# A change to a kernel

A Trainium2 kernel in Tile. Each change is traced through the code before it is run; then its result is given, and at the end why.

## The inputs

From the reference program:

~~~python
D_MODEL = 1024
BATCH = 1
SEQ = 512
DEPTH = 1
CTX_LEN = 256
GRID_W = 64
MIX_WIDTH = D_MODEL
FOURIER_WIDTH = MIX_WIDTH // 2
LRU_WIDTH = MIX_WIDTH // 2
FOURIER_HEADS = 8
FOURIER_HEAD_DIM = FOURIER_WIDTH // FOURIER_HEADS
LRU_HEADS = 8
LRU_HEAD_DIM = LRU_WIDTH // LRU_HEADS
IN_WIDTH = FOURIER_WIDTH + 2 * LRU_WIDTH
CONV_W = 4
LRU_C = 8.0
PEER_HEADS = 8
PEER_NKEYS = 128
PEER_EXPERTS = PEER_NKEYS * PEER_NKEYS
PEER_KEY_HALF = 128
PEER_TOPK = 16
PEER_CHUNK = 128
N_MOD = 6
EPS = 1e-6
kernel_name = 'hybrid_fnet_rglru_peer_block'
_drawn_inputs = setup_inputs
def setup_inputs(seed: int = 0) -> dict:
    key = jax.random.key(seed)
    ks = jax.random.split(key, 24)
    D = D_MODEL
    def nrm(k, shape, scale):
        return jax.random.normal(k, shape, jnp.float32) * scale
    u = jax.random.uniform(ks[14], (DEPTH, 2, LRU_WIDTH), jnp.float32, minval=0.9, maxval=0.999)
    a0 = u ** (1.0 / LRU_C)
    return {
        'x': nrm(ks[0], (BATCH, SEQ, D), 1.0),
        'c': nrm(ks[1], (BATCH, D), 1.0),
        'ctx': nrm(ks[2], (BATCH, CTX_LEN, D), 1.0),
        'c_ctx': nrm(ks[3], (D,), 1.0),
        'w_mod': nrm(ks[4], (DEPTH, D, N_MOD * D), 0.5 * D ** -0.5),
        'b_mod': nrm(ks[5], (DEPTH, N_MOD * D), 0.02),
        'norm1_g': 1.0 + nrm(ks[6], (DEPTH, D), 0.02),
        'w_in': nrm(ks[7], (DEPTH, D, IN_WIDTH), D ** -0.5),
        'conv_w': nrm(ks[8], (DEPTH, CONV_W, LRU_WIDTH), CONV_W ** -0.5),
        'conv_b': nrm(ks[9], (DEPTH, LRU_WIDTH), 0.02),
        'lru_w_a': nrm(ks[10], (DEPTH, 2, LRU_HEADS, LRU_HEAD_DIM, LRU_HEAD_DIM), LRU_HEAD_DIM ** -0.5),
        'lru_b_a': nrm(ks[11], (DEPTH, 2, LRU_WIDTH), 0.02),
        'lru_w_x': nrm(ks[12], (DEPTH, 2, LRU_HEADS, LRU_HEAD_DIM, LRU_HEAD_DIM), LRU_HEAD_DIM ** -0.5),
        'lru_b_x': nrm(ks[13], (DEPTH, 2, LRU_WIDTH), 0.02),
        'lru_lambda': jnp.log(a0) - jnp.log1p(-a0),
        'fourier_out_g': 1.0 + nrm(ks[15], (DEPTH, FOURIER_WIDTH), 0.02),
        'lru_out_g': 1.0 + nrm(ks[16], (DEPTH, LRU_WIDTH), 0.02),
        'w_out': nrm(ks[17], (DEPTH, MIX_WIDTH, D), MIX_WIDTH ** -0.5),
        'norm2_g': 1.0 + nrm(ks[18], (DEPTH, D), 0.02),
        'peer_w_q': nrm(ks[19], (DEPTH, D, PEER_HEADS * 2 * PEER_KEY_HALF), D ** -0.5),
        'peer_sub_keys': nrm(ks[20], (DEPTH, PEER_HEADS, 2, PEER_NKEYS, PEER_KEY_HALF), PEER_KEY_HALF ** -0.5),
        'peer_u': nrm(ks[21], (DEPTH, PEER_EXPERTS, D), D ** -0.5),
        'peer_v': nrm(ks[22], (DEPTH, PEER_EXPERTS, D), PEER_HEADS ** -0.5),
        'final_norm_g': 1.0 + nrm(ks[23], (D,), 0.02),
    }
def setup_inputs(seed=0):
    import zlib
    import numpy as np
    out = dict(_drawn_inputs(seed))
    spreads = {}
    factors = {'ctx': 3.404,
     'norm1_g': 7.05,
     'conv_b': 7.899,
     'lru_b_a': 27.992,
     'lru_b_x': 24.215,
     'fourier_out_g': 22.073,
     'lru_out_g': 53.708,
     'norm2_g': 28.134,
     'final_norm_g': 25.378}
    for name, (base, spread) in spreads.items():
        noise = np.random.default_rng([zlib.crc32(name.encode()), seed]).standard_normal(out[name].shape)
        drawn = base * np.exp(spread * noise) if base else spread * noise
        out[name] = __import__('jax').numpy.asarray(drawn.astype(out[name].dtype))
    for name, factor in factors.items():
        out[name] = (out[name] * factor).astype(out[name].dtype)
    return out
~~~

## The kernel

This version passes the check below. Parts that the changes do not touch are left out, as marked.

~~~python
import itertools
from contextlib import ExitStack
import numpy as np
import concourse.bass as bass
import concourse.tile as tile
from concourse import mybir
F32 = mybir.dt.float32
F32R = mybir.dt.float32r
F16 = mybir.dt.float16
U32 = mybir.dt.uint32
I32 = mybir.dt.int32
AF = mybir.ActivationFunctionType
ALU = mybir.AluOpType
P = 128
T = 512
C = 256
L = C + T
ND = 8
NB = 4
EPS = 1e-6
GSC = 8192.0
ROWLEN = [16, 8, 5, 4, 3, 2, 2, 2] + [1] * 8
START = [sum(ROWLEN[:r]) for r in range(16)]
NCAND = 50
TC = 16
TG = 128
TD = T - TG
NCH = TD // TC
# ... lines 29 to 42 stand in the diff
    V, S, G, PE = nc.vector, nc.scalar, nc.gpsimd, nc.tensor
    es = ExitStack()
    cpool = es.enter_context(tc.tile_pool(name="const", bufs=1))
    xpool = es.enter_context(tc.tile_pool(name="xres", bufs=1))
    raws = es.enter_context(tc.tile_pool(name="raw", bufs=2))
    wspl = es.enter_context(tc.tile_pool(name="wsplit", bufs=2))
    psum = es.enter_context(tc.tile_pool(name="psum", bufs=1, space=bass.MemoryType.PSUM))
    dpool = es.enter_context(tc.tile_pool(name="dram", bufs=1, space=bass.MemoryType.DRAM))
    def act(o, i, f, bias=None, scale=None, **kw):
        if bias is not None:
            kw["bias"] = bias
        if scale is not None:
            kw["scale"] = scale
        return S.activation(o, i, f, **kw)
    def after(ins, prev, why):
        if prev is not None:
            tc.add_manual_dep(ins, prev.name,
# ... lines 60 to 64 left out
    def in_order(first, engines):
        ins = traced()
        k = next(n for n in reversed(range(len(ins))) if ins[n] is first)
        prev = {}
        for i in list(ins[k:]):
# ... lines 70 to 72 left out
        return ins[-1], prev
    def hold_back(mark, engines):
        at, prev = mark
        ins = traced()
        k = next(n for n in reversed(range(len(ins))) if ins[n] is at)
        for i in list(ins[k + 1:]):
            if i.engine in engines and i.engine in prev:
                after(i, prev[i.engine], "program order")
    def tact(*a, **kw):
        ins = act(*a, **kw).ins
        after(ins, last[0], "activation table order")
        last[0] = ins
    def pst(tag="ps", n=512, dt=F32):
        return psum.tile([P, n], dt, tag=tag, name="ps_" + tag, bufs={"ps": 5, "pm": 1, "pa": 2}[tag])
    def load(ap, st="", cuts=1):
        t = raws.tile([P, 2048], F32, tag="raw" + st, name="raw")
        n = 2048 // cuts
        for c in range(cuts):
            nc.sync.dma_start(t[:, c * n:(c + 1) * n], ap[:, c * n:(c + 1) * n])
        return t
    lo_ins = [None]
    lo_by = [G]
    def split(dst, src, lo_eng=None):
        act(dst[0], src, AF.Copy)
        lo_ins[0] = (lo_eng or V).tensor_tensor(dst[1], src, dst[0].bitcast(F32), op=ALU.subtract).ins
        return dst
    def split_w(raw, h, lo_eng=None, st=""):
        return split((wspl.tile([P, 1024], F32R, tag="whi" + st, name="whi"),
                      wspl.tile([P, 1024], F32R, tag="wlo" + st, name="wlo")),
                     raw[:, h * 1024:(h + 1) * 1024], lo_eng)
    def mm3(ps, a, b, start, stop):
        PE.matmul(ps, a[0], b[0], start=start, stop=False)
        PE.matmul(ps, a[0], b[1], start=False, stop=False)
        PE.matmul(ps, a[1], b[0], start=False, stop=stop)
    def cut(pair, sl):
        return pair[0][:, sl], pair[1][:, sl]
    vec = cpool.tile([P, NV], F32, name="vec")
    first_load = nc.sync.dma_start(vec, vecs).ins
    ones = cpool.tile([P, P], F32, name="ones")
    V.memset(ones, 1.0)
    epst = cpool.tile([P, 1], F32, name="epst")
    V.memset(epst, EPS)
    mods = cpool.tile([P, 48], F32, name="mods")
    modc = cpool.tile([P, 16], F32, name="modc")
    def rsqrt(r, m, ss, n):
        tact(r, ss, AF.Abs_reciprocal_sqrt, bias=epst, scale=1.0 / n)
        V.tensor_scalar(m, ss, 1.0 / n, EPS, op0=ALU.mult, op1=ALU.add)
        V.scalar_tensor_tensor(m, m, -0.5, r, op0=ALU.mult, op1=ALU.mult)
        V.tensor_tensor(m, m, r, op=ALU.mult)
        V.scalar_tensor_tensor(r, m, 1.5, r, op0=ALU.add, op1=ALU.mult)
    x2 = [xpool.tile([P, T], F32, name=f"x{d}") for d in range(ND)]
    rstd2 = xpool.tile([P, T], F32, name="rstd2")
    p1 = ExitStack()
    bp = p1.enter_context(tc.tile_pool(name="b", bufs=NBUF))
    p1c = p1.enter_context(tc.tile_pool(name="p1c", bufs=1))
    def bt(dt=F32, n=L):
        return bp.tile([P, n], dt, tag="b", name="b")
    def bt2(n):
# ... lines 131 to 170 stand in the diff
    start = traced()[-1]
    lam = vec[:, V_LAM:V_LAM + 8]
    sp, e_, s_, q_, z8, n8 = (cpool.tile([P, 8], F32, name=n) for n in ("sp", "e_", "s_", "q_", "z8", "n8"))
    tact(e_, lam, AF.Abs)
# ... lines 175 to 220 stand in the diff
        for d in ds:
            sq = bt()
            act(sq[:, :n], src[d], AF.Square)
            if n == T:
                if d % 2 == 0:
                    even = sq
# ... lines 227 to 284 stand in the diff
        V.tensor_tensor(s_, s_, e_, op=ALU.mult)
        V.tensor_tensor(q_, s_, s_, op=ALU.mult)
        V.memset(sp, 1.0 / 17)
        yield
        for n in (15, 13, 11, 9, 7, 5, 3, 1):
            V.tensor_tensor(sp, sp, q_, op=ALU.mult)
            V.tensor_scalar(sp, sp, 1.0 / n, None, op0=ALU.add)
            if n in (11, 5):
                yield
        V.tensor_tensor(sp, sp, s_, op=ALU.mult)
        V.tensor_scalar(e_, lam, -1.0, 0.0, op0=ALU.mult, op1=ALU.max)
        V.scalar_tensor_tensor(sp, sp, 2.0, e_, op0=ALU.mult, op1=ALU.add)
# ... lines 297 to 307 stand in the diff
    for n in range(2):
        pad = p1c.tile([P, 259 + 8 * 67], F32, name=f"pad{n}")
        G.memset(pad, 0.0)
        pads.append(pad)
    def u_evac(k, psc, psx):
        pad = pads[k % 2]
        act(pad[:, 2:258], psc[:, :C], AF.Copy)
        act(pad[:, 259:].rearrange("p (r w) -> p r w", r=8)[:, :, 2:66],
            psx.rearrange("p (r w) -> p r w", r=8), AF.Copy)
    def conv(k):
        pad = pads[k % 2]
        pc = pad[:, :259]
        px = pad[:, 259:].rearrange("p (r w) -> p r w", r=8)
        y = bt()
        yc = y[:, :C]
        yx = y[:, C:].rearrange("p (r w) -> p r w", r=8)
        for j in range(4):
            cw = vec[:, V_CW + 4 * j + k:V_CW + 4 * j + k + 1]
            cb = vec[:, V_CB + k:V_CB + k + 1]
            if j == 0:
                V.tensor_scalar(yc, pc[:, 0:C], cw, cb, op0=ALU.mult, op1=ALU.add)
                V.tensor_scalar(yx, px[:, :, 0:64], cw, cb, op0=ALU.mult, op1=ALU.add)
            else:
                V.scalar_tensor_tensor(yc, pc[:, j:j + C], cw, yc, op0=ALU.mult, op1=ALU.add)
                V.scalar_tensor_tensor(yx, px[:, :, j:j + 64], cw, yx, op0=ALU.mult, op1=ALU.add)
        if "y" in dbg:
            nc.sync.dma_start(dbg["y"][k], y)
        ys[k] = (y, bt2(L))
    def y_split(k):
        split(ys[k][1], ys[k][0])
# ... lines 338 to 341 left out
    def gates(k):
        w, h = k // 2, k % 2
        y, yp = ys[k]
        for dr in range(2):
            gt = []
            for g in range(2):
                o = ((dr * 2 + g) * 2 + h) * P
                a = cut(gp[w], slice(o, o + P))
                psc = pst()
                psx = pst()
                mm3(psc[:, :C], a, cut(yp, slice(0, C)), True, True)
                mm3(psx, a, cut(yp, slice(C, L)), True, True)
                r = bt()
                o = (V_BA if g == 0 else V_BX) + 4 * dr + k
                tact(r[:, :C], psc[:, :C], AF.Sigmoid, bias=vec[:, o:o + 1])
                tact(r[:, C:], psx, AF.Sigmoid, bias=vec[:, o:o + 1])
                gt.append(r)
            G.tensor_tensor(gt[1], gt[1], y, op=ALU.mult)
            rr[k, dr], xx[k, dr] = gt
    aa = {}
    def decays(ks):
        for k in ks:
            for dr in range(2):
                o = 4 * dr + k
                r = rr[k, dr]
                a = aa[k, dr] = bt()
                tact(a, r, AF.Exp, scale=n8[:, o:o + 1])
                tact(r, r, AF.Tanh, scale=z8[:, o:o + 1])
                a2 = bt()
                G.tensor_tensor(a2, a, a, op=ALU.mult)
                V.scalar_tensor_tensor(r, a2, 1.0, r, op0=ALU.add, op1=ALU.mult)
    def scans(ks):
        for k in ks:
            for dr in range(2):
                r, xi, a = rr[k, dr], xx[k, dr], aa[k, dr]
                tact(r, r, AF.Sqrt)
                V.tensor_tensor(xi, xi, r, op=ALU.mult)
                if dr == 0:
                    V.tensor_tensor_scan(r, a, xi, 0.0, op0=ALU.mult, op1=ALU.add)
                    hsum.append(r)
                else:
                    V.tensor_tensor_scan(r[:, C - 1::-1], a[:, C - 1::-1], xi[:, C - 1::-1], 0.0,
                                         op0=ALU.mult, op1=ALU.add)
                    V.tensor_tensor_scan(r[:, L - 1:C - 1:-1], a[:, L - 1:C - 1:-1], xi[:, L - 1:C - 1:-1],
                                         r[:, 0:1], op0=ALU.mult, op1=ALU.add)
                    G.tensor_tensor(hsum[-1][:, C:], hsum[-1][:, C:], r[:, C:], op=ALU.add)
    c64_sb = p1c.tile([P, 2, 2, P], F32R, name="c64_sb")
    G.dma_start(c64_sb, c64)
    gel = []
    rawg = {}
    wpg = {}
    def gate_weights(k):
        w, h = k // 2, k % 2
        if h == 0:
            rawg[0] = load(wg[w], "U")
        wpg[k] = split_w(rawg[0], h, V, "U")
    def gate_branch(k):
# ... lines 399 to 405 stand in the diff
        pss = (pst(), pst())
        for d in range(ND):
            a = cut(wpu1[k % 2], slice(d * P, (d + 1) * P))
# ... lines 409 to 423 stand in the diff
    gp[0] = split_w(graw, 0)
    conv(0)
    y_split(0)
    u_block(2)
    gate_weights(0)
    conv(1)
    gates(0)
    y_split(1)
    conv(2)
    mod_cols(0)
    u_block(3)
    gate_weights(1)
    gates(1)
    y_split(2)
    conv(3)
    mod_cols(1)
# ... lines 440 to 445 left out
    gp[1] = split_w(graw, 1)
    scans([0, 1])
    mod_cols(2)
# ... lines 449 to 451 left out
    mod_cols(3)
    fps = [pst() for _ in range(4)]
    rawf = [load(wf[w]) for w in range(2)]
    def f_weights(k):
        return split_w(rawf[k // 2], k % 2)
    def f_mm(k, wp):
        for e in range(2):
            d = 2 * k + e
            b = cut(wp, slice(e * 512, (e + 1) * 512))
            for t4 in range(4):
                mm3(fps[t4], cut(hx[d], slice(C + t4 * P, C + (t4 + 1) * P)), b, d == 0, d == ND - 1)
    f0 = f_weights(0)
    f1 = f_weights(1)
    mod_cols(4, "U")
    mod_cols(5, "U")
# ... lines 467 to 471 left out
    f_mm(1, f1)
    mod_cols(6, "U")
    f1 = f_weights(3)
    scans([2])
    f_mm(2, f0)
    f_mm(3, f1)
    raw = load(dft, "U")
    dsb = [split_w(raw, s, V, "U") for s in range(2)]
    rawo = [load(wo[w]) for w in range(2)]
    def out_weights(k):
        wp = split_w(rawo[k // 2], k % 2, V, ("", "U")[k // 2 % 2])
        if k % 2 and k < 4:
            rawo.append(load(wo[2 + k // 2]))
        return wp
# ... lines 486 to 494 stand in the diff
            for t4 in range(4):
                a = cut(fs[t4], slice(k * P, (k + 1) * P))
                mm3(ps[:, s * 256:(s + 1) * 256], a, cut(dsb[s], slice(t4 * 256, (t4 + 1) * 256)), t4 == 0, t4 == 3)
        return split(bt2(512), ps)
    def dft_head(k, ab):
        pA = pst("pa")
        pB = pst("pa")
        mm3(pA[:, :258], (c64_sb[:, 0, 0], c64_sb[:, 0, 1]), cut(ab, slice(0, 258)), True, True)
        mm3(pB[:, :256], (c64_sb[:, 1, 0], c64_sb[:, 1, 1]), cut(ab, slice(256, 512)), True, True)
        bs = bt(F32, 256)
        act(bs, pB[:, :256], AF.Copy)
        Y = bt(F32, 512)
        act(Y[:, 0:257:256], pA[:, 0:257:256], AF.Copy)
        V.tensor_tensor(Y[:, 1:256], pA[:, 1:256], bs[:, 1:256], op=ALU.subtract)
        V.tensor_tensor(Y[:, 511:256:-1], pA[:, 1:256], bs[:, 1:256], op=ALU.add)
        if "fm" in dbg:
            nc.sync.dma_start(dbg["fm"][k], Y)
        return Y
    def scaled_split(src, col):
        hi, lo = bt2(512)
        act(hi, src, AF.Copy, scale=col)
        V.scalar_tensor_tensor(lo, src, col, hi.bitcast(F32), op0=ALU.mult, op1=ALU.subtract)
        return hi, lo
    def dft_out(k, Y):
        Ys.append(scaled_split(Y, vec[:, V_FG + k:V_FG + k + 1]))
    def dft_sum(k, Y):
        act(Y, Y, AF.Square)
        if k:
            G.tensor_tensor(Y0, Y0, Y, op=ALU.add)
    def rec_out(k):
        rx = hsum[k][:, C:]
        V.tensor_tensor(rx, rx, gel[k], op=ALU.mult)
        if "rx" in dbg:
            nc.sync.dma_start(dbg["rx"][k], rx)
        sq = sqr if k == 0 else bt(F32, 512)
        act(sq, rx, AF.Square)
        if k:
            G.tensor_tensor(sqr, sqr, sq, op=ALU.add)
    for k in range(NB):
        tact(gel[k], gel[k], AF.Gelu_apprx_tanh)
    ab0 = dft_seq(0)
    ab1 = dft_seq(1)
    sqr = bt(F32, 512)
# ... lines 538 to 553 stand in the diff
    dft_out(3, Y3)
    wpo[2] = out_weights(2)
    wpo[3] = out_weights(3)
    dft_sum(1, Y1)
    dft_sum(2, Y2)
    dft_sum(3, Y3)
    mr = []
    def rec_norm(k):
        rx = hsum[k][:, C:]
        G.tensor_tensor(rx, rx, r, op=ALU.mult)
        mr.append(scaled_split(rx, vec[:, V_LG + k:V_LG + k + 1]))
    def out_mm(k, wp, ms):
        pss = []
        for e in range(2):
            ps = pst("ps")
            for c in range(NB):
                o = (e * 4 + c) * P
                mm3(ps, cut(wp, slice(o, o + P)), ms[c], c == 0, c == NB - 1)
            pss.append(ps)
        return pss
    def out_add(k, pss, r=None):
        for e in range(2):
            d = 2 * (k % 4) + e
            if r is None:
                V.scalar_tensor_tensor(x2[d], pss[e], mods[:, 16 + d:17 + d], x2[d], op0=ALU.mult, op1=ALU.add)
            else:
                t = bt(F32, 512)
# ... lines 581 to 603 stand in the diff
            rsqrt(rF, bt(F32, 512), ssf, 512)
            r = bt(F32, 512)
            rsqrt(r, bt(F32, 512), ssr, 512)
        out_add(k, pss, rF if k < 4 else None)
        if k > 4:
            x2_sums(k - 5)
        if k + 4 < 8:
            wpo[k + 4] = out_weights(k + 4)
        if 0 < k < 3:
            rec_norm(2 * k - 2)
            rec_norm(2 * k - 1)
# ... lines 615 to 622 stand in the diff
            nc.sync.dma_start(dbg["x2"][d], x2[d])
    hold_back(opened, (S.engine, V.engine, PE.engine))
    p1.close()
    if "stop1" in dbg:
        for d in range(ND):
            nc.sync.dma_start(out[d], x2[d])
        es.close()
        return
    hp = es.enter_context(tc.tile_pool(name="h2", bufs=1))
    ap_ = es.enter_context(tc.tile_pool(name="acts", bufs=3))
    pt0 = ExitStack()
    tp = pt0.enter_context(tc.tile_pool(name="tmp", bufs=4))
    A2 = hp.tile([P, ND], F32, name="A2")
    V.tensor_scalar(A2, mods[:, 32:40], 1.0, None, op0=ALU.add)
    V.tensor_tensor(A2, A2, vec[:, V_N2:V_N2 + 8], op=ALU.mult)
    eyeR = hp.tile([P, P], F32R, name="eyeR")
    G.dma_start(eyeR, eye)
    def tmp():
        return tp.tile([P, T], F32, tag="sq", name="sq")
    h2 = []
    for d in range(ND):
        xn = tmp()
        hi, lo = hp.tile([P, T], F32R, name=f"h2h{d}"), hp.tile([P, T], F32R, name=f"h2l{d}")
        shift = mods[:, 24 + d:25 + d]
        V.scalar_tensor_tensor(xn, x2[d], A2[:, d:d + 1], rstd2, op0=ALU.mult, op1=ALU.mult)
        act(hi, xn, AF.Identity, bias=shift)
        V.scalar_tensor_tensor(lo, xn, shift, hi.bitcast(F32), op0=ALU.add, op1=ALU.subtract)
        h2.append((hi, lo))
# ... lines 651 to 659 left out
    qp = pq.enter_context(tc.tile_pool(name="q", bufs=2))
    def transposed(n):
        return tpool.tile([P, T], F16, name=n)
    posT, i1T, i2T, ghT, glT = (transposed(n) for n in ("posT", "i1T", "i2T", "ghT", "glT"))
    M = qp.tile([P, 4, 2, 8, 16], F32, name="M", bufs=1)
    I = qp.tile([P, 4, 2, 8, 16], U32, name="I", bufs=1)
    SC = qp.tile([P, 4, 8, 16], F32, name="SC", bufs=1)
    PO = qp.tile([P, 4, 8, 16], U32, name="PO", bufs=1)
    def top16(src, n, vals, idx):
        V.max(vals[:, 0:8], src)
        V.max_index(idx[:, 0:8], vals[:, 0:8], src)
        rest = qp.tile([P, n], F32, tag=f"rest{n}", name="rest")
        V.match_replace(rest, vals[:, 0:8], src, -3.4e38)
        V.max(vals[:, 8:16], rest)
        V.max_index(idx[:, 8:16], vals[:, 8:16], rest)
    def scores(h, p, kp, qT):
        sc = qp.tile([P, T], F32, tag="sc", name="sc")
        for b in range(2):
            ps = pst().rearrange("p (t c) -> p t c", t=2)
            for t in range(2):
                a = cut(qT, slice((2 * b + t) * P, (2 * b + t + 1) * P))
                PE.matmul(ps[:, t], a[0], kp[:, p].rearrange("p c k -> p (c k)"), start=True, stop=False)
                PE.matmul(ps[:, t, :P], a[1], kp[:, p, 0], start=False, stop=True)
            sc2 = qp.tile([P, 2, 256], F32, tag="sc2", name="sc2")
            act(sc2, ps, AF.Copy)
            G.tensor_tensor(sc[:, b * 256:(b + 1) * 256].rearrange("p (t k) -> p t k", t=2),
                            sc2[:, :, :P], sc2[:, :, P:], op=ALU.add)
        for t4 in range(4):
            top16(sc[:, t4 * P:(t4 + 1) * P], P, M[:, t4, p, h], I[:, t4, p, h])
# ... lines 689 to 693 left out
        for a in range(8):
            n = ROWLEN[a]
            V.tensor_tensor(cand[:, :, START[a]:START[a] + n], s2[:, :, 0:n],
                            s1[:, :, a:a + 1].to_broadcast([P, 4, n]), op=ALU.add)
        V.tensor_tensor(cand[:, :, 42:50], s1[:, :, 8:16], s2[:, :, 0:1].to_broadcast([P, 4, 8]), op=ALU.add)
        for t4 in range(4):
            top16(cand[:, t4], NCAND, SC[:, t4, h], PO[:, t4, h])
    def turn(n):
        return ("", "U")[n % 2]
    def act_tile():
        return ap_.tile([P, JG // 2, TD], F32, tag="act", name="act")
    def steps_a(g, lo_eng, done):
        for w in range(JG // 2):
            raw = load(u[g * (JG // 2) + w], "U" if lo_eng else turn(w))
            for h in range(2):
                wp = split_w(raw, h, lo_by[0] if lo_eng else None, "U" if lo_eng else turn(h))
                ps = pst("pa")
                for d in range(ND):
                    mm3(ps[:, :TD], cut(wp, slice(d * P, (d + 1) * P)), cut(h2[d], slice(TG, T)),
# ... lines 713 to 722 left out
    spilled = itertools.chain.from_iterable(steps_a(g, G, spill) for g in range(NSP))
    late = None
    for h in range(8):
        raw = load(wq[h])
        kraw = qp.tile([P, 256], F32, tag="kraw", name="kraw")
        nc.sync.dma_start(kraw, keys[h])
        kp = qp.tile([P, 2, 2, P], F32R, tag="kp", name="kp")
        split((kp[:, :, 0], kp[:, :, 1]), kraw.rearrange("p (s k) -> p s k", s=2), G)
        for p in range(2):
            wp = split_w(raw, p, G)
            ps = pst()
            for d in range(ND):
                mm3(ps, cut(wp, slice(d * P, (d + 1) * P)), h2[d], d == 0, d == ND - 1)
            qT = split((qp.tile([P, T], F32R, tag="qhi", name="qhi"),
                        qp.tile([P, T], F32R, tag="qlo", name="qlo")), ps)
# ... lines 738 to 746 left out
    V.tensor_tensor(EX, SCv, SCv[:, :, 0:1].to_broadcast([P, 32, 16]), op=ALU.subtract)
    act(EX, EX, AF.Exp)
    V.tensor_reduce(Z, EX, axis=mybir.AxisListType.X, op=ALU.add)
# ... lines 750 to 755 left out
    V.tensor_tensor(GL, EXv, GH, op=ALU.subtract)
# ... lines 757 to 764 left out
    r1T = qp.tile([P, T], F16, name="r1T", bufs=1)
    r2T = qp.tile([P, T], F16, name="r2T", bufs=1)
    for dst, src in ((posT, lambda a: PH[:, a]), (r1T, lambda a: IH[:, a, 0]), (r2T, lambda a: IH[:, a, 1]),
                     (ghT, lambda a: GH[:, a]), (glT, lambda a: GL[:, a])):
        ps = pst()
        for a in range(4):
            PE.matmul(ps[:, a * P:(a + 1) * P], src(a), ident, start=True, stop=True)
        act(dst, ps, AF.Copy)
    def gather_idx(dst, rT, base, terms, cond, op):
        acc = pst("pm")
        n = len(terms)
        todo = []
        def add(k, t):
            PE.matmul(acc, ident, t, start=(k == 0), stop=(k == n - 1))
        for k, (c, thr) in enumerate(terms):
            if c is None:
                PE.matmul(acc, selt[:, base + k], rT, start=(k == 0), stop=(k == n - 1))
                continue
            ps = pst()
            PE.matmul(ps, selt[:, base + k], rT, start=True, stop=True)
            t = qp.tile([P, T], F16, tag="lk", name="lk", bufs=3)
            V.scalar_tensor_tensor(t, cond, float(thr), ps, op0=op, op1=ALU.mult)
            todo.append((k, t))
            if len(todo) > 2:
                add(*todo.pop(0))
            if k % 4 == 3:
                next(spilled)
        for z in todo:
            add(*z)
        act(dst, acc, AF.Copy)
    gather_idx(i1T, r1T, 0, [(None, 0)] + [(1, START[a]) for a in range(1, 16)], posT, ALU.is_ge)
    bT = qp.tile([P, T], F16, name="bT", bufs=1)
    V.tensor_scalar(bT, posT, 40.0, None, op0=ALU.subtract)
    V.scalar_tensor_tensor(bT, posT, 42.0, bT, op0=ALU.is_ge, op1=ALU.mult)
    V.tensor_tensor(bT, posT, bT, op=ALU.subtract)
# ... lines 800 to 802 left out
        V.tensor_tensor(bT, bT, m, op=ALU.subtract)
# ... lines 804 to 814 left out
    iof = raws.tile([P, P, 2], F32, tag="raw", name="iof")
    G.iota(iof, pattern=[[1, P], [0, 2]], base=0, channel_multiplier=0, allow_small_or_imprecise_dtypes=True)
# ... lines 817 to 821 left out
    for ch in range(NCH):
        sl = slice(TG + ch * TC, TG + (ch + 1) * TC)
# ... lines 824 to 829 left out
        V.tensor_tensor(X0, iob, row(i1T), op=ALU.is_equal)
        V.tensor_tensor(Y0, iob, row(i2T), op=ALU.is_equal)
        V.tensor_tensor(Y1, Y0, row(ghT), op=ALU.mult)
        V.tensor_tensor(Y2, Y0, row(glT), op=ALU.mult)
# ... lines 834 to 844 left out
    for _ in spilled:
        pass
    po.close()
    pt.close()
    wpool = es.enter_context(tc.tile_pool(name="wts", bufs=NW))
    gpool = es.enter_context(tc.tile_pool(name="gts", bufs=2))
    rp = es.enter_context(tc.tile_pool(name="rows", bufs=3))
    class Weights:
        def __init__(self, g, at=None):
# ... lines 854 to 869 left out
        def make(self):
            j = len(self.ws)
            if j < JG:
                if self.n == j:
                    self.mul()
                self.ws.append(split((wpool.tile([P, TD], F32R, tag="wh", name="wh"),
                                      wpool.tile([P, TD], F32R, tag="wl", name="wl")),
                                     self.at[j // 4][:, j % 4]))
    def phase_v(g, cur, nxt=None):
# ... lines 879 to 881 left out
        for w in range(4):
            raw = load(v[4 * g + w], turn(w))
            for h in range(2):
                d = 2 * w + h
                wp = split_w(raw, h, None, turn(h))
                ps = pst()
                for j in range(JG):
                    mm3(ps[:, :TD], cut(wp, slice(j * P, (j + 1) * P)), ws[j], j == 0, j == JG - 1)
                xd = x2[d][:, TG:]
                V.scalar_tensor_tensor(xd, ps[:, :TD], mods[:, 40 + d:41 + d], xd, op0=ALU.mult, op1=ALU.add)
                if g == order[-1]:
                    sq = sum_squares(oacc, d, slice(TG, T), TD)
# ... lines 894 to 897 left out
        return sq if g == order[-1] else None
# ... lines 899 to 901 left out
    for z in range(2):
        ps = pst()
        for k in range(4):
            d = 4 * z + k
            o = ps[:, k * P:(k + 1) * P]
            PE.matmul(o, h2[d][0][:, 0:P], eyeR, start=True, stop=False)
            PE.matmul(o, h2[d][1][:, 0:P], eyeR, start=False, stop=True)
        act(hrow[:, z * 512:(z + 1) * 512], ps, AF.Copy)
# ... lines 910 to 912 left out
    def fetch(tab, s):
        t = rp.tile([P, 1024], F32, tag="row", name="row")
        G.indirect_dma_start(out=t[:TG], out_offset=None, in_=tab,
                                   in_offset=bass.IndirectOffsetOnAxis(ap=eidx[:TG, s:s + 1], axis=0))
        return t[:TG]
    def row_u(s):
        t = fetch(urow, s)
        ins = V.scalar_tensor_tensor(t, t, 1.0, hrow[:TG], op0=ALU.mult, op1=ALU.mult,
                                     accum_out=dots[:TG, s:s + 1])
        after(ins.ins, pace[0], "rows spread over the groups")
# ... lines 923 to 927 left out
    def row_v(s):
        t = fetch(vrow, s)
        o = oacc[:TG]
        if s == 0:
            ins = V.tensor_scalar(o, t, gw[:TG, s:s + 1], None, op0=ALU.mult)
        else:
            ins = V.scalar_tensor_tensor(o, t, gw[:TG, s:s + 1], o, op0=ALU.mult, op1=ALU.add)
        after(ins.ins, pace[0], "rows spread over the groups")
# ... lines 936 to 943 left out
    def sum_squares(acc, d, sl, n):
        sq = tmp2()[:, :n] if d else acc[:, :n]
        act(sq, x2[d][:, sl], AF.Square)
        if 0 < d < ND - 1:
            G.tensor_tensor(acc[:, :n], acc[:, :n], sq, op=ALU.add)
        return sq
    def finish(acc, sq, sl, n):
        ss = pst("pa")
        PE.matmul(ss[:, :n], ones, acc[:, :n], start=True, stop=False)
        PE.matmul(ss[:, :n], ones, sq, start=False, stop=True)
        m = tmp2()
        r = tmp2()
        for d in (1, 3, 5):
            act(x2[d][:, sl], x2[d][:, sl], AF.Copy, scale=vec[:, V_FN + d:V_FN + d + 1])
        rsqrt(r[:, :n], m[:, :n], ss[:, :n], 1024)
        for d in range(ND):
            xd = x2[d][:, sl]
            if d in (1, 3, 5):
                G.tensor_tensor(xd, xd, r[:, :n], op=ALU.mult)
            else:
                V.scalar_tensor_tensor(xd, xd, vec[:, V_FN + d:V_FN + d + 1], r[:, :n], op0=ALU.mult, op1=ALU.mult)
            nc.sync.dma_start(out[d][:, sl], xd)
    def rows_done():
        oh = rp.tile([P, 1024], F32R, tag="row", name="row")
        ol = rp.tile([P, 1024], F32R, tag="row", name="row")
        split((oh, ol), oacc)
        for d in range(ND):
            ps = pst()
            PE.matmul(ps[:, :TG], oh[:, d * P:(d + 1) * P], eyeR[:, :TG], start=True, stop=False)
            PE.matmul(ps[:, :TG], ol[:, d * P:(d + 1) * P], eyeR[:, :TG], start=False, stop=True)
            xd = x2[d][:, :TG]
            V.scalar_tensor_tensor(xd, ps[:, :TG], mods[:, 40 + d:41 + d], xd, op0=ALU.mult, op1=ALU.add)
            sq = sum_squares(hrow, d, slice(0, TG), TG)
        finish(hrow, sq, slice(0, TG), TG)
# ... lines 978 to 981 left out
    for n in share:
        place.append(place[-1] + n)
# ... lines 984 to 993 left out
    def phase_a(g, cur=None):
        at = []
        for _ in steps_a(g, None, lambda g, z, t: at.append(t)):
# ... lines 997 to 1001 left out
    for g in order:
# ... lines 1003 to 1005 left out
            nxt = Weights((g + 1) % NG) if g != order[-1] else None
        sq = phase_v(g, cur, nxt)
        cur = nxt
    finish(oacc, sq, slice(TG, T), TD)
    es.close()
def r12(a):
    a = np.ascontiguousarray(a, dtype=np.float32)
    b = a.view(np.uint32).astype(np.uint64)
    b = (b + 0x7FF + ((b >> 12) & 1)) & 0xFFFFF000
    return b.astype(np.uint32).view(np.float32)
def hilo(c):
    hi = r12(c.astype(np.float32))
    return hi, r12((c - hi.astype(np.float64)).astype(np.float32))
def prep(i):
# ... lines 1020 to 1034 stand in the diff
    a["wu"] = st(w[:, 512:1024])
    a["wg"] = st(w[:, 1024:])
    gt = np.zeros((P, 2, 2, 2, 2, P), np.float32)
    for g, n in enumerate(("lru_w_a", "lru_w_x")):
        z = i[n][0].reshape(2, 2, 2, 2, 64, 64)
        for s in range(2):
            gt[64 * s:64 * s + 64, :, :, g, :, 64 * s:64 * s + 64] = z[:, :, :, s].transpose(3, 1, 0, 2, 4)
    a["wgate"] = gt.reshape(P, 2048)
    a["wo"] = (i["w_out"][0].reshape(2, 4, P, 2, 4, P).transpose(0, 3, 2, 4, 1, 5)
               .reshape(4, P, 2048))
    a["wq"] = i["peer_w_q"][0].reshape(ND, P, 8, 2, P).transpose(2, 1, 3, 0, 4).reshape(8, P, 2048)
    a["keys"] = i["peer_sub_keys"][0].transpose(0, 3, 1, 2).reshape(8, P, 256)
    a["u"] = i["peer_u"][0].reshape(P, 64, 2, ND, P).transpose(1, 4, 2, 3, 0).reshape(64, P, 2048)
    a["v"] = (i["peer_v"][0].reshape(P, NG, JG, 4, 2, P).transpose(1, 3, 0, 4, 2, 5)
              .reshape(NG * 4, P, 2048))
    a["urow"] = i["peer_u"][0]
    a["vrow"] = i["peer_v"][0]
    t = np.arange(T)[:, None]
    k = np.arange(256)[None]
    ang = 2 * np.pi * ((t * k) % T) / T
    z = np.stack([np.cos(ang), np.sin(ang)]).astype(np.float32)
    z[1, :, 0] = 1.0 - 2.0 * (np.arange(T) % 2)
    a["dft"] = z.reshape(2, 4, P, 256).transpose(2, 0, 1, 3).reshape(P, 2048)
    m = np.arange(64)
    ang = 2 * np.pi * ((m[:, None] * m[None]) % 64) / 64
    nrm = 1.0 / np.sqrt(512.0 * 64.0)
    bd = np.zeros((2, P, P))
    for s in range(2):
        bd[0, 64 * s:64 * s + 64, 64 * s:64 * s + 64] = np.cos(ang) * nrm
        bd[1, 64 * s:64 * s + 64, 64 * s:64 * s + 64] = np.sin(ang) * nrm
    a["c64"] = np.stack([np.stack(hilo(bd[0])), np.stack(hilo(bd[1]))]).transpose(2, 0, 1, 3)
    a["sel"] = consts_sel()
    a["eye"] = np.eye(P, dtype=np.float32)
    return {n: np.ascontiguousarray(z) for n, z in a.items()}
def consts_sel():
    s = np.zeros((16, P, P), np.float32)
    for a in range(16):
        for h in range(8):
# ... lines 1073 to 1079 stand in the diff
    import concourse.tile as _tile
    from concourse import mybir as _mybir
    from concourse.bass_utils import run_bass_kernel_spmd as _run
    arr = prep({k: np.asarray(z) for k, z in inputs.items()})
    nc = _bacc.Bacc("TRN2", target_bir_lowering=False, num_devices=1)
    args = [nc.dram_tensor(n, arr[n].shape, _mybir.dt.from_np(arr[n].dtype), kind="ExternalInput").ap()
            for n in NAMES]
    o = nc.dram_tensor("out", (ND, P, T), F32, kind="ExternalOutput").ap()
    with _tile.TileContext(nc) as tc:
        build(tc, *args, o)
    r = _run(nc, [arr], core_ids=[0])
    return np.ascontiguousarray(r.results[0]["out"].reshape(1024, T).T)[None]
~~~

## The check

Each version is built for the chip and then run in the instruction-level simulator with its race detector on. The run must end, and the outputs must be finite and agree with the reference within bounds. A version can fail by a data race, a semaphore race, a deadlock, NaN or inf, wrong values, a read of memory that it has not written, or a refusal by the build. The simulator fills memory that was never written with NaN and refuses most reads of bytes that still belong to an earlier tile. Tile gives a tile its slot at its first write; tiles of one tag take their slots in the order in which the code first writes them, while other ready work may be reordered; a deadlock over slots is found when the kernel is built. The race detector takes semaphore waits and drains, with what follows from them, as order. Queue order serves between TensorE's matmuls and transposes, except in the row-tile case below; on another engine it does not order a compute instruction's write after an earlier compute instruction's read, whatever the distance. It also counts as data races, when nothing orders them, two engines on one PSUM bank and 32-partition quadrant, reads included; two matmuls from different row tiles of one tiling mode into one bank and quadrant; and two Pool instructions in which different Q7 cores both read or both write the same 16 partitions, the cores being counted from each operand's start partition. A wait on an engine's compute instruction covers its earlier compute instructions. Most reads of SBUF or PSUM bytes last written under another tensor's name are refused, padding included.

## Change 1, to the kernel above

~~~diff
--- before.py
+++ after.py
@@ -29,14 +29,14 @@
 NSP = 5
 JG = 8
 NG = P // JG
-V_BMOD, V_N1, V_N2, V_FN, V_CW, V_CB, V_BA, V_BX, V_LAM, V_FG, V_LG = (
-    0, 48, 56, 64, 72, 88, 92, 100, 108, 116, 120)
-NV = 124
+V_BMOD, V_N1, V_N2, V_FN, V_CW, V_CB, V_BA, V_BX, V_LAM, V_FG, V_LG, V_SEL = (
+    0, 48, 56, 64, 72, 88, 92, 100, 108, 116, 120, 124)
+NV = 132
 NBUF = 35
 NACT = 20
 NW = 8
 RA, RV, RS = 15, 13, 11
-def build(tc, xT, ctxT, c2, c2t, vecs, wm, wsh_d, wu, wf, wg, wgate, wo, wq, keys, u, v, urow, vrow,
+def build(tc, xT, ctxT, c2t, vecs, wm, wu, wf, wg, wgate, wo, wq, keys, u, v, urow, vrow,
           dft, c64, sel, eye, out, dbg=None):
     nc = tc.nc
     dbg = dbg or {}
@@ -131,40 +131,22 @@
         return bt(F32R, n), bt(F32R, n)
     cc = cpool.tile([P, ND, 2], F32, name="cc")
     nc.sync.dma_start(cc, c2t)
-    sil = [p1c.tile([P, 1024], F32, name="sil"), p1c.tile([P, 1024], F32, tag="t4k", name="t4k")]
-    for z in range(2):
-        nc.sync.dma_start(sil[z], bass.AP(tensor=c2.tensor, offset=c2.offset + z * 1024, ap=[[0, P], [1, 1024]]))
-    i2 = cpool.tile([2, 2], F32, name="i2")
-    nc.sync.dma_start(i2, eye[0:2, 0:2])
+    gel2 = p1c.tile([P, 1024], F32, name="gel2")
+    cc32 = cpool.tile([P, ND, 32], F32, name="cc32")
+    V.memset(cc32, 0.0)
     xn = [bt() for d in range(ND)]
-    wsc = {}
-    def load_sc(w):
-        if w < 2:
-            t = load(wm[w], "U")
-            wsc[2 * w], wsc[2 * w + 1] = t[:, :1024], t[:, 1024:]
-        else:
-            for b, tag in enumerate(("whiU", "wloU")):
-                t = wsc[2 * w + b] = wspl.tile([P, 1024], F32, tag=tag, name=tag)
-                nc.sync.dma_start(t, wm[w, :, b * 1024:(b + 1) * 1024])
-    wsh = {}
-    def load_sh(n, ds):
-        for d in ds:
-            wsh[d, n] = bt(F32, 512)
-            nc.sync.dma_start(wsh[d, n], wsh_d[d, n])
-    load_sc(0)
-    load_sc(1)
-    for d in range(4):
+    rawm = {}
+    def mod_load(n, st=""):
+        rawm[n] = load(wm[n // 8, n % 8], st)
+    for d in range(ND):
         nc.sync.dma_start(x2[d], xT[d])
-    load_sc(2)
-    for d in range(4, ND):
-        nc.sync.dma_start(x2[d], xT[d])
-    load_sc(3)
-    load_sh(0, range(4))
+    for n in range(4):
+        mod_load(n, ("", "U")[n % 2])
     for d in range(ND):
         nc.sync.dma_start(xn[d][:, :C], ctxT[d])
-    load_sh(0, range(4, ND))
+    for n in range(4, 8):
+        mod_load(n, ("", "U")[n % 2])
     rawu = {0: load(wu[0], cuts=2)}
-    load_sh(1, range(ND))
     rawu[1] = load(wu[1], "U")
     graw = load(wgate)
     in_order(first_load, (nc.sync.engine,))
@@ -175,46 +157,28 @@
     tact(e_, e_, AF.Exp, scale=-1.0)
     sg = cpool.tile([P, ND, 2], F32, name="sg")
     tact(sg, cc, AF.Sigmoid)
-    V.tensor_tensor(cc, cc, sg, op=ALU.mult)
-    for z in range(2):
-        for q in range(2):
-            sg = bt(F32, 512)
-            o = sil[z][:, q * 512:(q + 1) * 512]
-            tact(sg, o, AF.Sigmoid)
-            V.tensor_tensor(o, o, sg, op=ALU.mult)
-    def mod_dot(dst, wt, z):
-        junk = p1c.tile([P, 1024], mybir.dt.bfloat16, tag="junk", name="junk")
-        return V.scalar_tensor_tensor(junk, wt, 1.0, sil[z], op0=ALU.mult, op1=ALU.mult, accum_out=dst).ins
-    def mod_bias(a, b):
-        V.tensor_tensor(mods[:, a:b], mods[:, a:b], vec[:, V_BMOD + a:V_BMOD + b], op=ALU.add)
-    def sc_dots(w):
-        for k in (2 * w, 2 * w + 1):
-            mod_dot(mods[:, 8 + k:9 + k], wsc[k], 0)
-            tag = ("whi", "wlo")[k % 2]
-            pr = wspl.tile([P, 1024], F32, tag=tag, name=tag)
-            G.tensor_tensor(pr, wsc[k], sil[1], op=ALU.mult)
-            prods.append((pr, modc[:, 8 + k:9 + k]))
-    prods = []
-    def sc_sums(n):
-        for _ in range(n):
-            pr, dst = prods.pop(0)
-            act(pr, pr, AF.Copy, accum_out=dst)
-    shp = [pst("pa"), pst("pa")]
-    shr = [bt(F32, 512), bt(F32, 512)]
-    shT = pst("pm", 16)
-    shv = shT.rearrange("p (d z) -> p z d", z=2)
+    V.tensor_tensor(cc32[:, :, 0:2], cc, sg, op=ALU.mult)
+    modp = {}
+    def mod_mm(n):
+        m, d = n // 8, n % 8
+        if d == 0:
+            modp[m] = pst("pm")
+        t = rawm.pop(n)
+        for j in range(4):
+            PE.matmul(modp[m][32 * j:32 * j + 32], cc32[:, d], t[:, j * 512:(j + 1) * 512],
+                      start=(d == 0), stop=(d == ND - 1))
+    def mod_out(m):
+        sb = bt(F32, 512)
+        act(sb, modp[m], AF.Copy)
+        pT = pst("pa", 32)
+        for b in range(4):
+            PE.matmul(pT[:, 8 * b:8 * b + 8], sb[:, b * P:(b + 1) * P], vec[:, V_SEL:V_SEL + 8], start=True, stop=True)
+        pv = pT.rearrange("p (b j z) -> p z j b", b=4, j=4)
+        for z, mm in enumerate((mods, modc)[:2 if m == 0 else 1]):
+            sl = slice(16 * m, 16 * m + 16)
+            V.tensor_tensor(mm[:, sl].rearrange("p (j b) -> p j b", j=4), pv[:, z],
+                            vec[:, V_BMOD + 16 * m:V_BMOD + 16 * m + 16].rearrange("p (j b) -> p j b", j=4), op=ALU.add)
     hx = []
-    def shift_mm(n, ds):
-        for d in ds:
-            PE.matmul(shp[n][:2], cc[:, d, :], wsh[d, n], start=(d == 0), stop=(d == ND - 1))
-        if d == ND - 1:
-            act(shr[n][:2], shp[n][:2], AF.Copy)
-    def shift_cols(n):
-        for d in range(4 * n, 4 * n + 4):
-            PE.matmul(shT[:, 2 * d:2 * d + 2], shr[n][:2, d % 4 * P:(d % 4 + 1) * P], i2, start=True, stop=True)
-        sl = slice(4 * n, 4 * n + 4)
-        for z, mm in enumerate((mods, modc)):
-            V.tensor_tensor(mm[:, sl], shv[:, z, sl], vec[:, V_BMOD + 4 * n:V_BMOD + 4 * n + 4], op=ALU.add)
     rstd = bt()
     m = bt()
     def mean_squares(src, n, ss, ds):
@@ -227,58 +191,44 @@
                     continue
                 V.tensor_tensor(sq[:, :n], sq[:, :n], even[:, :n], op=ALU.add)
             PE.matmul(ss[:, :n], ones, sq[:, :n], start=(d < 2 if n == T else d == 0), stop=(d == ND - 1))
-    def norm1(eng, d, src, sl):
-        eng.tensor_tensor(xn[d][:, sl], src, rstd[:, sl], op=ALU.mult)
     sx, sc = slice(C, L), slice(0, C)
     ssx, ssc = pst(), pst()[:, :C]
-    sc_dots(0)
-    sc_dots(1)
-    mean_squares(x2, T, ssx, range(4))
-    sc_sums(2)
-    sc_dots(2)
-    mean_squares(x2, T, ssx, range(4, ND))
-    sc_sums(2)
+    mean_squares(x2, T, ssx, range(ND))
     rsqrt(rstd[:, sx], m[:, sx], ssx, 1024)
-    shift_mm(0, range(4))
-    sc_sums(2)
-    sc_dots(3)
-    for d in range(4):
-        norm1(V, d, x2[d], sx)
-        norm1(G, 4 + d, x2[4 + d], sx)
+    for n in range(3):
+        mod_mm(n)
     mean_squares([xn[d][:, sc] for d in range(ND)], C, ssc, range(ND))
-    sc_sums(2)
     rsqrt(rstd[:, sc], m[:, sc], ssc, 1024)
-    shift_mm(0, range(4, ND))
+    for n in range(3, 8):
+        mod_mm(n)
+    mod_out(0)
     A1 = cpool.tile([P, 2, ND], F32, name="A1")
     for z, mm in enumerate((mods, modc)):
-        V.tensor_tensor(mm[:, 8:16], mm[:, 8:16], vec[:, V_BMOD + 8:V_BMOD + 16], op=ALU.add)
         V.scalar_tensor_tensor(A1[:, z], mm[:, 8:16], 1.0, vec[:, V_N1:V_N1 + 8], op0=ALU.add, op1=ALU.mult)
-    for d in range(4):
-        norm1(V, d, xn[d][:, sc], sc)
-        norm1(G, 4 + d, xn[4 + d][:, sc], sc)
-    shift_cols(0)
-    def make_hx(d):
-        act(xn[d][:, :C], xn[d][:, :C], AF.Identity, bias=modc[:, d:d + 1], scale=A1[:, 1, d:d + 1])
-        act(xn[d][:, C:], xn[d][:, C:], AF.Identity, bias=mods[:, d:d + 1], scale=A1[:, 0, d:d + 1])
-        hx.append(split(bt2(L), xn[d]))
-        if "hx" in dbg:
-            nc.sync.dma_start(dbg["hx"][d], xn[d])
+    def hx_norm(d):
+        hx.append(bt2(L))
+        for z, src, sl, mm in ((1, xn[d][:, sc], sc, modc), (0, x2[d], sx, mods)):
+            V.scalar_tensor_tensor(xn[d][:, sl], src, A1[:, z, d:d + 1], rstd[:, sl], op0=ALU.mult, op1=ALU.mult)
+            act(hx[d][0][:, sl], xn[d][:, sl], AF.Identity, bias=mm[:, d:d + 1])
+    def hx_low(d):
+        for sl, mm in ((sc, modc), (sx, mods)):
+            V.scalar_tensor_tensor(hx[d][1][:, sl], xn[d][:, sl], mm[:, d:d + 1], hx[d][0][:, sl].bitcast(F32),
+                                   op0=ALU.add, op1=ALU.subtract)
     pss0 = [(pst(), pst()) for h in range(2)]
     def u_mm(pss, wps, d):
         for h in range(2):
             a = cut(wps[h], slice(d * P, (d + 1) * P))
             mm3(pss[h][0][:, :C], a, cut(hx[d], slice(0, C)), d == 0, d == ND - 1)
             mm3(pss[h][1], a, cut(hx[d], slice(C, L)), d == 0, d == ND - 1)
+    hx_norm(0)
     wpu = [split_w(rawu[0], 0)]
-    make_hx(0)
-    wpu.append(split_w(rawu[0], 1, G))
-    for d in range(1, 4):
-        make_hx(d)
-    shift_mm(1, range(4))
+    hx_norm(1)
+    hx_low(0)
+    wpu.append(split_w(rawu[0], 1))
+    hx_norm(2)
+    hx_low(1)
     u_mm(pss0, wpu, 0)
-    shift_mm(1, range(4, ND))
     u_mm(pss0, wpu, 1)
-    shift_cols(1)
     def decay_rates():
         V.tensor_scalar(s_, e_, 2.0, None, op0=ALU.add)
         V.reciprocal(s_, s_)
@@ -297,11 +247,15 @@
         V.tensor_scalar(z8, sp, 8.0, None, op0=ALU.mult)
         V.tensor_scalar(n8, sp, -8.0, None, op0=ALU.mult)
     decay = decay_rates()
-    for d in range(4, ND):
-        make_hx(d)
+    for d in range(3, ND):
+        hx_norm(d)
+        hx_low(d - 1)
         next(decay, None)
-    for d in range(2, ND):
-        u_mm(pss0, wpu, d)
+        u_mm(pss0, wpu, d - 1)
+    hx_low(ND - 1)
+    u_mm(pss0, wpu, ND - 1)
+    for _ in decay:
+        pass
     wpu1 = [split_w(rawu[1], h, V, "U") for h in range(2)]
     opened = in_order(start, (PE.engine, S.engine, V.engine))
     pads = []
@@ -399,7 +353,7 @@
         ps = pst("pa")
         for d in range(ND):
             mm3(ps, cut(wpg[k], slice(d * P, (d + 1) * P)), cut(hx[d], slice(C, L)), d == 0, d == ND - 1)
-        t = sil[1][:, k * 512:(k + 1) * 512] if k < 2 else bt(F32, 512)
+        t = gel2[:, k * 512:(k + 1) * 512] if k < 2 else bt(F32, 512)
         act(t, ps, AF.Copy)
         gel.append(t)
     def u_block(k):
@@ -409,15 +363,12 @@
             mm3(pss[0][:, :C], a, cut(hx[d], slice(0, C)), d == 0, d == ND - 1)
             mm3(pss[1], a, cut(hx[d], slice(C, L)), d == 0, d == ND - 1)
         u_evac(k, *pss)
-    rawm = {}
-    def mod_col(k, st="U"):
-        w, b = k // 2, k % 2
-        if b == 0:
-            rawm[0] = load(wm[4 + w], st)
-        mod_dot(mods[:, 16 + k:17 + k], rawm[0][:, b * 1024:(b + 1) * 1024], 0)
     def mod_cols(w, st=""):
-        mod_col(2 * w, st)
-        mod_col(2 * w + 1, st)
+        mod_load(8 + w, st)
+        if w:
+            mod_mm(7 + w)
+        if w == 8:
+            mod_out(1)
     start = traced()[-1]
     u_evac(0, *pss0[0])
     u_evac(1, *pss0[1])
@@ -486,9 +437,7 @@
     fs = [split(bt2(512), fps[t4]) for t4 in range(4)]
     scans([3])
     wpo = {k: out_weights(k) for k in range(2)}
-    mod_bias(16, 24)
     Ys = []
-    ssf = pst("pm")
     def dft_seq(k):
         ps = pst()
         for s in range(2):
@@ -538,16 +487,14 @@
     for k in range(NB):
         rec_out(k)
     Y0 = dft_head(0, ab0)
-    mod_col(14)
+    mod_cols(7, "U")
     ab0 = dft_seq(2)
-    mod_col(15)
     Y1 = dft_head(1, ab1)
     dft_out(0, Y0)
     ab1 = dft_seq(3)
-    mod_col(16)
     Y2 = dft_head(2, ab0)
     dft_out(1, Y1)
-    mod_col(17)
+    mod_cols(8, "U")
     Y3 = dft_head(3, ab1)
     dft_out(2, Y2)
     dft_sum(0, Y0)
@@ -581,23 +528,25 @@
                 V.scalar_tensor_tensor(t, pss[e], mods[:, 16 + d:17 + d], r, op0=ALU.mult, op1=ALU.mult)
                 G.tensor_tensor(x2[d], x2[d], t, op=ALU.add)
     sq2 = bt(F32, 512)
-    ss2 = pst("pa")
+    ss2 = []
     def x2_sums(k):
+        if k == 3:
+            ss2.append(pst("pa"))
         for e in range(2):
             d = 2 * k + e
             sq = bt(F32, 512) if d else sq2
             act(sq, x2[d], AF.Square)
             if d == ND - 1:
-                PE.matmul(ss2, ones, sq, start=False, stop=True)
+                PE.matmul(ss2[0], ones, sq, start=False, stop=True)
             elif d == ND - 2:
-                PE.matmul(ss2, ones, sq2, start=True, stop=False)
-                PE.matmul(ss2, ones, sq, start=False, stop=False)
+                PE.matmul(ss2[0], ones, sq2, start=True, stop=False)
+                PE.matmul(ss2[0], ones, sq, start=False, stop=False)
             elif d:
                 G.tensor_tensor(sq2, sq2, sq, op=ALU.add)
     for k in range(8):
         pss = out_mm(k, wpo[k], Ys if k < 4 else mr)
         if k == 0:
-            ssr = pst("pa")
+            ssf, ssr = pst("pa"), pst("pa")
             PE.matmul(ssf, ones, Y0, start=True, stop=True)
             PE.matmul(ssr, ones, sqr, start=True, stop=True)
             rF = bt(F32, 512)
@@ -615,8 +564,9 @@
         if k < 7:
             mod_cols(9 + k, "U")
     x2_sums(3)
-    rsqrt(rstd2, bt(F32, 512), ss2, 1024)
-    mod_bias(24, 48)
+    rsqrt(rstd2, bt(F32, 512), ss2[0], 1024)
+    mod_mm(23)
+    mod_out(2)
     in_order(start, (PE.engine, S.engine, V.engine))
     if "x2" in dbg:
         for d in range(ND):
@@ -1020,15 +970,14 @@
     a = {}
     a["xT"] = i["x"][0].T.reshape(ND, P, T)
     a["ctxT"] = i["ctx"][0].T.reshape(ND, P, C)
-    a["c2"] = np.stack([i["c"][0], i["c_ctx"]])
     cols = lambda z: z.reshape(-1, P).T
     a["vecs"] = np.concatenate([cols(z) for z in (
         i["b_mod"][0], i["norm1_g"][0], i["norm2_g"][0], i["final_norm_g"], i["conv_w"][0],
         i["conv_b"][0], i["lru_b_a"][0], i["lru_b_x"][0], i["lru_lambda"][0],
-        i["fourier_out_g"][0], i["lru_out_g"][0])], 1)
-    a["c2t"] = a["c2"].reshape(2, ND, P).transpose(2, 1, 0)
-    a["wm"] = i["w_mod"][0][:, 1024:].reshape(1024, 20, 2, P).transpose(1, 3, 2, 0).reshape(20, P, 2048)
-    a["wsh"] = i["w_mod"][0][:, :1024].reshape(ND, P, 2, 512).transpose(0, 2, 1, 3)
+        i["fourier_out_g"][0], i["lru_out_g"][0])]
+                               + [np.eye(P, dtype=np.float32).reshape(P, 4, 32)[:, :, :2].reshape(P, 8)], 1)
+    a["c2t"] = np.stack([i["c"][0], i["c_ctx"]]).reshape(2, ND, P).transpose(2, 1, 0)
+    a["wm"] = i["w_mod"][0].reshape(ND, P, 3, 2048).transpose(2, 0, 1, 3)
     w = i["w_in"][0]
     st = lambda m: m.reshape(ND, P, 2, 2, P).transpose(2, 1, 3, 0, 4).reshape(2, P, 2048)
     a["wf"] = w[:, :512].reshape(2, 4, P, 512).transpose(0, 2, 1, 3).reshape(2, P, 2048)
@@ -1073,7 +1022,7 @@
             s[a, h * 16 + a, h * 16:h * 16 + 16] = 1
     z = np.concatenate([s[:1], s[1:] - s[:-1], s, np.eye(P, dtype=np.float32)[None]])
     return z.transpose(1, 0, 2).astype(np.float16)
-NAMES = ["xT", "ctxT", "c2", "c2t", "vecs", "wm", "wsh", "wu", "wf", "wg", "wgate", "wo", "wq", "keys",
+NAMES = ["xT", "ctxT", "c2t", "vecs", "wm", "wu", "wf", "wg", "wgate", "wo", "wq", "keys",
          "u", "v", "urow", "vrow", "dft", "c64", "sel", "eye"]
 def kernel(**inputs):
     import concourse.bacc as _bacc
~~~

### Trace

1. The diff, in order.
- Header: `V_SEL` = 124, `NV` = 132; `c2` and `wsh_d` leave the arguments.
- Inputs: `sil`, `i2`, `wsc`, `wsh` go; `gel2` and `cc32` [P,8,32] arrive. `mod_load` puts [128,2048] blocks in tags "raw"/"rawU".
- Modulation: dot products become `mod_mm` into one "pm" bank and `mod_out` (a "b" tile, a "pa" bank, `mods`/`modc`).
- Norm 1: `norm1`/`make_hx` become `hx_norm`/`hx_low`; the decay generator is drained explicitly.
- `gate_branch` writes `gel2`; `mod_cols` loads block 8+w and multiplies block 7+w.
- `ssf` moves from "pm" to "pa"; `ss2` is taken late; `mod_mm(23)` and `mod_out(2)` close the phase.
- Host: `wm`, `c2t`, `vecs`, `NAMES`.

2. Values and indices. `wm` is `reshape(ND, P, 3, 2048).transpose(2, 0, 1, 3)`, so `wm[m, d]` is rows 128d.. and columns 2048m... `mod_mm` sums over d with `cc32[:, d]` (rows 0,1 = c, c_ctx; rows 2..31 zero), giving at partition 32j+z the columns 2048m+512j... The selector `np.eye(P).reshape(P,4,32)[:, :, :2]` has column 2j+z with its one at partition 32j+z. The matmul with `sb[:, b*P:(b+1)*P]` as stationary leaves `pT[p, 8b+2j+z]` = column 2048m+512j+128b+p. `pv` reads "(b j z) -> z j b" and writes `mods` column 16m+4j+b, which is exactly that column over 128. The bias slice uses the same order. For m=0, columns 0-7 shift and 8-15 scale; m=1 gives 16-31, m=2 gives 32-47. The numbers agree.

3. Do four column tiles share one bank safely? Outputs are partitions 0-31, 32-63, 64-95, 96-127, each with K=128, hence one row tile. The Trainium skill (PSUM) says that `first_mm` clears the bank on only the written quadrants, and that different column tiles may access one bank on disjoint partitions. `start=(d == 0)` appears once per quadrant and M=32 fills it. `act(sb, modp[m])` reads 128 partitions, all written. Start 96 is a legal column tile on the tensor engine page. No conflict.

4. In `mod_out`, four matmuls with `start=True` share the bank at disjoint columns; only bits are cleared and nothing accumulates later. Columns 0..31 are all written before the Vector read. That read has one PSUM input (`pv`) and one SBUF input (`vec`), which is legal. `vec` column 124..131 comes by its DMA under its own name.

5. Unwritten reads. `cc32` is memset whole, then `[:, :, 0:2]` overwritten. `xn[d][:, sc]` comes by DMA; `xn[d][:, sx]` is first written in `hx_norm` from `x2[d]`, then read. Both halves of `hx[d][0]` are written in `hx_norm` and both halves of `hx[d][1]` in `hx_low`. `u_mm(.., d-1)` follows `hx_low(d-1)`: `hx_low(0)` and `hx_low(1)` precede u_mm 0 and 1, d=3 gives low 2 then mm 2, and low 7, mm 7 follow the loop. `modc` is written for m=0 only, its 16 columns. Closed.

6. Formula: z=1 uses `modc` with A1[:,1], z=0 `mods` with A1[:,0]; (x·A1)·rstd + shift, low = xn+shift−hi. Same function as before. `mean_squares(x2, T, ssx, range(ND))` keeps the pairing, its first matmul at d=1 having start `d < 2`.

7. Deadlock over "raw" (2 slots) and "rawU" (2 slots), sync queue in order for the first loads? Loads 0..3 fill both tags, then the ctx loads, then load 4 waits for mm(0). PE order before mm(0) is `mean_squares(x2)`, whose x2 loads stand earlier; ctx squares need ctx loads, also before load 4. rawu[0] follows mm(4), rawu[1] mm(5), graw mm(6). No cycle.

8. The later loads, since each product now lags one load. Load 8 takes the slot of rawu[0]; graw is held until `gp[1]`. Load 9 needs mm(8) or `gp[1]`; mm(8) needs only load 8, and `gp[1]` does not need load 9. Loads 10, 11 follow mm(8), mm(9). rawf[0] needs mm(10), in `mod_cols(3)` just ahead. rawf[1] needs mm(11), which is in `mod_cols(4)`, or the splits of rawf[0]; PE there needs load 11 only, and the printed splits before it are k=0 and 1, both of rawf[0]. In U: loads 12, 13; 14 after mm(12); dft after mm(13); 15 after dft's splits or mm(14); 16..23 alternate, and mm(23) frees the last. Lines 467-471 are left out; the printed order suffices for this.

9. Coverage: `mod_cols` w=0..6, 7, 8, 9..15 load 8..23; products 8..22 occur in w=1..15 and 23 at the end. Block 15 is multiplied at w=8, just before `mod_out(1)`; out_add reads mods 16-23 afterwards. mods 24-47 are ready before `A2`.

10. PSUM tags: ps 5 + pm 1 + pa 2 = 8 banks. "pm" holds modp[0], modp[1], modp[2] in turn, and `mod_out(1)` copies modp[1] out before mm(16). If `ssf` had stayed in "pm" it would meet modp[2]; it is moved. "pa": pT(1) falls between head 2 and head 3, and waits on reads that stand earlier on S and V. ssf and ssr are read by the two rsqrt before ss2 is first written, at k=3. `x2_sums(3)` appends once and uses d=6, 7. Closed.

11. "b" has 35 slots. At the front: 8 xn + rstd + m + 16 hx = 26 plus a square or `sb`, with the 16 wsh tiles and 2 shr gone. At `mod_out(1)`: Ys 4, Y 3, ab 2, hsum 4, sqr 1, up to 8 fs and `sb`, about 23. It fits. SBUF shrinks: about 10 KiB goes (two sil, bf16 junk), about 5 KiB comes (`gel2`, `cc32`).

12. The decay generator: printed yields are 3, and five `next` calls plus the final loop exhaust it, so z8 and n8 exist before decays. Argument order matches `NAMES`. Removed G.norm1 and pr tiles take their waits with them; no survivor reads them in the printed lines.

13. Weighing: no fault follows from the printed lines. The riskiest new access is the four-quadrant accumulation in the single "pm" bank held across many blocks; `start=(d == 0)` per quadrant together with `ssf, ssr = pst("pa"), pst("pa")` closes it. The remaining doubt is the left-out lines around slot order. The forecast is a pass.

Verdict before the run: it passes the check (chance of passing: 82 in 100).

### Result

The version passed the check. It also gave the right result on a Trainium2 chip.

## Why change 1 passed

A near version deadlocked:

~~~text
DeadlockException: Deadlock detected!
Tile raw_1325 (needed by I-1326, InstDMACopy from kernel.py::91) is waiting for a slot of tag 'raw' (without tag= or offset=, a tile's tag is its name) of pool 'raw' (bufs=2); all of that tag's slots are held by raw_1198, raw_1232.
Tile raw_1638 (needed by I-1639, InstDMACopy from kernel.py::91) is waiting for a slot of tag 'rawU' of pool 'raw' (bufs=2); all of that tag's slots are held by raw_1533, raw_1586.
If the tiles on a line above must be live at the same time, raise bufs= for their tag or give some of them another tag.
  line 1037, in kernel: with _tile.TileContext(nc) as tc:
~~~

From that version to this one:

~~~diff
--- before.py
+++ after.py
@@ -488,5 +488,5 @@
         rec_out(k)
     Y0 = dft_head(0, ab0)
-    mod_cols(7)
+    mod_cols(7, "U")
     ab0 = dft_seq(2)
     Y1 = dft_head(1, ab1)
@@ -495,5 +495,5 @@
     Y2 = dft_head(2, ab0)
     dft_out(1, Y1)
-    mod_cols(8)
+    mod_cols(8, "U")
     Y3 = dft_head(3, ab1)
     dft_out(2, Y2)
~~~

The easiest break is where block 15 is loaded. Tag 'raw' has two slots. `out_weights(1)` does `rawo.append(load(wo[2 + k // 2]))`, so when `mod_cols(7)` is reached they hold `wo[1]` and `wo[2]`. `wo[1]` is freed only by the splits of `out_weights(2)` and `out_weights(3)`, written after `dft_out(3, Y3)`.

In the near version load 15 waits for that slot. `mod_mm(15)` and `mod_out(1)` stand earlier, in `mod_cols(8)`, and `in_order(start, (PE.engine, S.engine, V.engine))` keeps the later splits on S and V behind them. That is a cycle: load, product, `act(sb, modp[m], AF.Copy)`, split, load.

The message fits: raw_1325 is likely block 15 and raw_1198, raw_1232 likely `wo[1]` and `wo[2]`. The 'rawU' line is likely the consequence: loads 17 and 18 hold the slots, and their products stand behind `mod_mm(15)`.

With `mod_cols(7, "U")`, load 15 needs one of the two 'rawU' slots, held by load 14 and the dft block. The dft splits stand earlier, and `dft_seq(0)` reads their results before `mod_mm(14)` in PE order, so the dft slot is free first. `mod_cols(8, "U")` then needs the other slot, freed by `mod_mm(14)` in `mod_cols(7, "U")`. The rule is the two-slot limit in the message, plus the program order in the code. Whether `mod_cols(8)` alone would deadlock is not run.

The trace in hindsight. The forecast was right. Step 8 decided it: "15 after dft's splits or mm(14)" is the chain that `mod_cols(7, "U")` creates, and recounting the 'rawU' order 12, 13, 14, dft, 15, 16 confirms it. No step that decides the forecast is false. Step 10's "it would meet modp[2]" overstates: `ssf` is first written after `mod_out(1)` and read by `rsqrt` before `mod_mm(16)`, so in "pm" the two would only take turns. Step 8 does not follow the `wo` loads in 'raw', so it does not show why the default tag would fail, and step 13 ranks the "pm" accumulation as riskiest instead. The result settles the doubt about slot order; the chip result also supports the column-tile reading of step 3. Step 8 left lines 467-471 unseen, step 12 keeps to the printed lines, and step 11's 23 slots is an estimate.

To carry over. When a load is moved or given a tag with few slots, list who holds that tag at that point, and check that at least one holder's last reader stands before the load's own consumer in the forced engine order.
